# A change to a kernel

A Trainium2 kernel in Tile. Each change is traced through the code before it is run; then its result is given, and at the end why.

## The inputs

From the reference program:

~~~python
D_MODEL = 1024
BATCH = 1
SEQ = 256
DEPTH = 2
HEAD_DIM = 64
ROPE_THETA = 500000.0
ROT_DIM = HEAD_DIM // 4
BLOCK = 128
EPS = 1e-6
NEG = -1e30
DILATED_PATTERNS = ((128, 1), (512, 4), (2048, 16))
A_HEADS_PER_GROUP = 4
A_HEADS = A_HEADS_PER_GROUP * len(DILATED_PATTERNS)
A_WIDTH = A_HEADS * HEAD_DIM
A_OUT = A_HEADS_PER_GROUP * HEAD_DIM
B_HEADS = 4
B_QK_WIDTH = B_HEADS * 2 * HEAD_DIM
B_V_DIM = 2 * HEAD_DIM
B_V_WIDTH = B_HEADS * B_V_DIM
POOL_WINDOWS = (2, 4, 8, 16)
C_GROUPS = len(POOL_WINDOWS)
C_GROUP_DIM = 128
C_WIDTH = C_GROUPS * C_GROUP_DIM
N_BRANCH = 3
OFF_QA = 0
OFF_KA = OFF_QA + A_WIDTH
OFF_VA = OFF_KA + A_WIDTH
OFF_QB = OFF_VA + A_WIDTH
OFF_KB = OFF_QB + B_QK_WIDTH
OFF_VB = OFF_KB + B_QK_WIDTH
OFF_C = OFF_VB + B_V_WIDTH
OFF_G = OFF_C + C_WIDTH
IN_COLS = OFF_G + N_BRANCH * D_MODEL
D_FF = 3584
N_EXPERTS = 8
TOP_K = 2
N_DENSE = (DEPTH + 1) // 2
N_MOE = DEPTH // 2
kernel_name = "hybrid_dilated_diff_pool_moe_block"
~~~

The reference program's inputs, by name, type and shape:

~~~text
x: float32 [1, 256, 1024]
positions: int32 [1, 256]
norm1_g: float32 [2, 1024]
w_in: float32 [2, 1024, 7424]
b_gate: float32 [2, 3, 1024]
diff_lambda: float32 [2, 4, 64]
diff_subln_g: float32 [2, 128]
pool_w: float32 [2, 4, 128, 128]
pool_scale: float32 [2, 512]
w_proj_a: float32 [2, 256, 1024]
w_proj_b: float32 [2, 512, 1024]
w_proj_c: float32 [2, 512, 1024]
w_out: float32 [2, 1024, 1024]
norm2_g: float32 [2, 1024]
ffn_w_gate: float32 [1, 1024, 3584]
ffn_w_up: float32 [1, 1024, 3584]
ffn_w_down: float32 [1, 3584, 1024]
moe_router: float32 [1, 1024, 8]
moe_w_gate: float32 [1, 8, 1024, 3584]
moe_w_up: float32 [1, 8, 1024, 3584]
moe_w_down: float32 [1, 8, 3584, 1024]
final_norm_g: float32 [1024]
~~~

## The kernel

This version passes the check below. Parts that the changes do not touch are left out, as marked.

~~~python
import math
from contextlib import ExitStack
import numpy as np
import concourse.bass as bass
import concourse.tile as tile
from concourse import mybir
from concourse._compat import with_exitstack
F32 = mybir.dt.float32
F32R = mybir.dt.float32r
BF16 = mybir.dt.bfloat16
I32 = mybir.dt.int32
AF = mybir.ActivationFunctionType
OP = mybir.AluOpType
AX = mybir.AxisListType
T, DM, DEPTH, HD = 256, 1024, 2, 64
NT, KD = T // 128, DM // 128
EPS, NEG = 1e-6, -1e30
AH = 12
OFF_QA, OFF_KA, OFF_VA, OFF_QB, OFF_KB, OFF_VB, OFF_C, OFF_G = 0, 768, 1536, 2304, 2816, 3328, 3840, 4352
DFF, NE = 3584, 8
NBF = DFF // 512
POOL_WINDOWS = (2, 4, 8, 16)
DIL = ((128, 1), (512, 4), (2048, 16))
SCALE = HD ** -0.5
PI = math.pi
def _constants():
    parts, off = [], {}
    def put(name, a):
        off[name] = (sum(p.shape[1] for p in parts), a.shape[1])
        parts.append(np.ascontiguousarray(a, dtype=np.float32))
# ... lines 31 to 46 left out
    put("iota", np.tile(np.arange(1, 257), (128, 1)))
    put("tri", i[:, None] < i[None, :])
    put("low", np.tile((np.arange(NE)[None, :] < np.arange(NE)[:, None]).reshape(1, -1), (128, 1)))
    put("inv", np.tile(500000.0 ** (-np.arange(0, 16, 2) / 16.0), (128, 1)))
    return np.concatenate(parts, axis=1), off
def _two_pi_parts(n, bits):
    parts, rest = [], 2 * PI
    for _ in range(n):
        e = math.floor(math.log2(rest)) - bits + 1
        c = math.floor(rest / 2.0 ** e) * 2.0 ** e
        parts.append(c)
        rest -= c
    return parts + [rest]
class Cols:
    def __init__(self, pieces, per):
        self.pieces, self.per = pieces, per
    def at(self, k, i, n=128):
        return [a[:, k % self.per, i * n:(i + 1) * n] for a in self.pieces[k // self.per]]
    def dest(self, k, n, i):
        return [a[:, k % self.per:k % self.per + n, i * 128:(i + 1) * 128] for a in self.pieces[k // self.per]]
@with_exitstack
def trunk(ctx: ExitStack, tc: tile.TileContext, coff, cst, x, positions, norm1_g, w_in, b_gate, diff_lambda,
          diff_subln_g, pool_w, pool_scale, w_proj_a, w_proj_b, w_proj_c, w_out, norm2_g,
          ffn_w_gate, ffn_w_up, ffn_w_down, moe_router, moe_w_gate, moe_w_up, moe_w_down,
          final_norm_g, out, dbg=None):
    nc = tc.nc
    dbg = dbg or {}
    V, S, G, PE = nc.vector, nc.scalar, nc.gpsimd, nc.tensor
    WARM = (14, 10, 5, 8)
    RA, RB, WA, WB, LROPE, LC, TAB = 3, 3, 1, 2, 2, 2, 2
    CAPS = {"tmp": 4, "P": 6, "PT": 3, "A": 2, "B": 2}
    NRAW, NRAW2, NRAW3, NHALF = 3, 5, 5, 6
    cp = ctx.enter_context(tc.tile_pool(name="const", bufs=1))
    wp = ctx.enter_context(tc.tile_pool(name="weights", bufs=1))
    sp = ctx.enter_context(tc.tile_pool(name="state", bufs=1))
    pp = ctx.enter_context(tc.tile_pool(name="psum", bufs=4, space=bass.MemoryType.PSUM))
    ctx.enter_context(tc.manual_schedule())
    def acc():
        return pp.tile([128, 512], F32, tag="acc", name="acc")
    def tmp():
        return pp.tile([128, 512], F32, tag="tmp", name="tmp")
    plan, halves = [], []
    def use(src, fn):
        plan.append(("w", [len(raws)], fn))
        raws.append((src, src.shape[0] // 128, src.shape[1]))
        n = src.shape[0] * src.shape[1] // (128 * 1024)
        halves.extend((len(raws) - 1, h) for h in range(n))
        first.append(len(halves) - n)
    def use_group(srcs, fn):
        ids = []
        for s in srcs:
            use(s, None)
            ids += plan.pop()[1]
        plan.append(("g", ids, fn))
    def do(fn, *a):
        plan.append(("f", fn, a))
    raws, first = [], []
    raw_t, conv_t = {}, {}
    st = {"dma": 0, "conv": 0, "hi": 0, "rate": 2, "half": 0}
    rings = []
    def pump(limit=1 << 30):
        while st["dma"] < min(len(raws), limit):
            u = st["dma"]
            ring = next((q for q in rings if q[3] < q[2]), None)
            if ring is None:
                return
            ring[3] += 1
            src, nk, ncol = raws[u]
            r = ring[0].tile([128, 2048], F32, tag=ring[1], name=ring[1], bufs=ring[2])
            rk, sk = r[:, :nk * ncol].rearrange("p (k c) -> p k c", k=nk), src.rearrange("(k p) c -> p k c", p=128)
            for a, b in ((0, 2), (2, 4)) if limit == 1 else ((0, nk),):
                nc.sync.dma_start(rk[:, a:b], sk[:, a:b])
            raw_t[u] = (r, ring)
            st["dma"] += 1
    def convert_hi(upto):
        while st["hi"] < min(upto, len(halves)):
            u, h = halves[st["hi"]]
            hi = wp.tile([128, 1024], F32R, tag="wh", name="wh", bufs=NHALF)
            S.activation(hi, raw_t[u][0][:, h * 1024:(h + 1) * 1024], AF.Copy)
            conv_t[st["hi"]] = hi
            st["hi"] += 1
    def convert(upto):
        while st["conv"] < min(upto, len(halves)):
            j = st["conv"]
            u, h = halves[j]
            c = raws[u][2]
            convert_hi(j + 1)
            hi = conv_t[j]
            lo = wp.tile([128, 1024], F32R, tag="wl", name="wl", bufs=NHALF)
            V.tensor_tensor(lo, raw_t[u][0][:, h * 1024:(h + 1) * 1024], hi.bitcast(F32), op=OP.subtract)
            conv_t[j] = [t.rearrange("p (k c) -> p k c", c=c) for t in (hi, lo)]
            st["conv"] += 1
            if j + 1 == len(halves) or halves[j + 1][0] != u:
                raw_t.pop(u)[1][3] -= 1
                pump()
    bg = []
    def ready(lag=1, when=None, **holds):
        return lag, when, holds
    def add_bg(name, gen, prio=5):
        it = [name, gen, prio, 0, None, {}, {}]
        bg.append(it)
        bg.sort(key=lambda t: t[2])
        advance(it)
    def advance(it):
        it[5] = it[6]
        try:
            lag, when, holds = next(it[1]) or ready()
            it[3], it[4], it[6] = st["half"] + lag, when, holds
        except StopIteration:
            bg.remove(it)
    def allowed(it, rush=False):
        if it[4] is not None and not it[4]() or not rush and it[3] > st["half"]:
            return False
        return all(n + sum(o[5].get(k, 0) for o in bg if o is not it) <= CAPS[k] for k, n in it[6].items())
    def step_bg():
        st["half"] += 1
        n = st["rate"]
        for it in list(bg):
            if n and allowed(it):
                advance(it)
                n -= 1
    def pending(pre):
        return any(it[0].startswith(pre) for it in bg)
    def finish_bg(name=""):
        while pending(name):
            it = next((it for it in bg if it[0].startswith(name) and allowed(it, True)), None)
            if it is None:
                it = next(it for it in bg if allowed(it, True))
            advance(it)
            st["half"] += 1
    def run_plan():
        for op in plan:
            if op[0] == "f":
                op[1](*op[2])
                continue
            js = [j for u in op[1] for j in range(first[u], first[u + 1] if u + 1 < len(first) else len(halves))]
            if op[0] == "w":
                for h, j in enumerate(js):
                    convert(j + NHALF)
                    op[2](h, *conv_t.pop(j))
                    step_bg()
            else:
                def get(n):
                    convert(js[n] + 1)
                    return conv_t[js[n]]
                op[2](get, js[0])
                for j in js:
                    conv_t.pop(j)
                step_bg()
        for q in (plan, halves, raws, first):
            q.clear()
        st.update(dma=0, conv=0, hi=0)
    def mm3(ps, xh, xl, wh, wl, start, stop):
        PE.matmul(ps, xh, wl, start=start, stop=False)
        PE.matmul(ps, xh, wh, start=False, stop=False)
        PE.matmul(ps, xl, wh, start=False, stop=stop)
    def split(hi, lo, src, scale=None):
        if scale is None:
            S.activation(hi, src, AF.Copy)
            V.tensor_tensor(lo, src, hi.bitcast(F32), op=OP.subtract)
        else:
            S.activation(hi, src, AF.Copy, scale=scale)
            V.scalar_tensor_tensor(lo, src, scale, hi.bitcast(F32), op0=OP.mult, op1=OP.subtract)
    def const(name, lo=0, hi=None):
        o, n = coff[name]
        return cst[:, o + lo:o + (n if hi is None else hi)]
    def load_const(name, eng=None):
        t = cp.tile([128, coff[name][1]], F32, tag=name, name=name)
        nc.sync.dma_start(t, const(name))
        return t
    xt = [sp.tile([128, DM], F32, tag=f"x{i}", name=f"x{i}") for i in range(NT)]
    def bcast(src, n, tag, bufs=1, eng=None, pool=None):
        t = (pool or sp).tile([128, n], F32, tag=tag, name=tag, bufs=bufs)
        nc.sync.dma_start(t, bass.AP(tensor=src.tensor, offset=src.offset, ap=[[0, 128], [1, n]]))
        return t
    def gain(src, eng=None):
        return bcast(src, DM, "gain", eng=eng)
    junk = cp.tile([128, 256], BF16, tag="junk", name="junk")
    V.memset(junk, 0.0)
    def warm(n):
        p = tmp()
        for _ in range(2 * n):
            PE.matmul(p[:, :256], junk[:, :128], junk, start=True, stop=True)
    def small(n, name, dt=F32, bufs=2):
        return sp.tile([128, n], dt, tag=name, name=name, bufs=bufs)
    def rsqrt(ssq, n, mean, mul=1.0, step=lambda: None):
        v = small(n, f"rv{n}")
        V.tensor_scalar(v, ssq[:, 0:n], -0.5 / mean, -0.5 * EPS, op0=OP.mult, op1=OP.add)
# ... lines 235 to 249 left out
    def gained(i, n):
        if n == 0:
            st["y", i] = sp.tile([128, DM], F32, tag="nat", name="nat", bufs=2)
        c = slice(n * 512, (n + 1) * 512)
        V.tensor_tensor(st["y", i][:, c], xt[i][:, c], st["gb"][:, c], op=OP.mult)
    def add(i, n, ps):
        c = slice(n * 512, (n + 1) * 512)
        V.tensor_tensor(xt[i][:, c], xt[i][:, c], ps[n][i], op=OP.add)
    def squares(i, n):
        if (i, n) == (0, 0):
            st["ssq"] = small(2 * NT, "ssq")
            st["sq"] = tmp()
        S.activation(st["sq"], xt[i][:, n * 512:(n + 1) * 512], AF.Square,
                     accum_out=st["ssq"][:, n * 2 + i:n * 2 + i + 1])
    def inv_rms(step=lambda: None):
        q = st["ssq"]
        V.tensor_tensor(q[:, 0:2], q[:, 0:2], q[:, 2:4], op=OP.add)
        step()
        st["r"] = rsqrt(q, NT, DM, step=step)
    def of(r, i):
        return r[:, i:i + 1]
    def transposed(y, i, dst, k0, scale=None, bank=tmp):
        p = bank()
        for k in range(4):
            PE.transpose(p[:, k * 128:(k + 1) * 128], y[:, k * 128:(k + 1) * 128], ident)
        n = min(4, dst.per)
        for k in range(0, 4, n):
            hi, lo = dst.dest(k0 + k, n, i)
            split(hi, lo, p[:, k * 128:(k + n) * 128].rearrange("p (k t) -> p k t", k=n), scale)
    def new_hT():
        return Cols([[sp.tile([128, KD, T], F32R, tag=t, name=t) for t in ("hTh", "hTl")]], KD)
    def pieces(pool, tag, bufs, n):
        return Cols([[pool.tile([128, 2, T], F32R, tag=tag, name="cols", bufs=bufs) for _ in range(2)]
                     for _ in range(n // 2)], 2)
    def begin_T(i, bank=tmp, halves=(0, 1)):
        if i == 0:
            st["hT"] = st["new"]()
        for h in halves:
            transposed(st["y", i][:, h * 512:(h + 1) * 512], i, st["hT"], h * 4, bank=bank)
    def last_group(ps, mm, route=False):
        def fn(get, j):
            hs = [get(n) for n in range(4)]
            convert(j + 5)
            for n in range(2):
                mm(0, n, hs)
            for n in range(2):
                add(0, n, ps)
                gained(0, n)
            convert(j + 6)
            mm(1, 0, hs)
            add(1, 0, ps)
            gained(1, 0)
            begin_T(0)
            if route:
                for n in range(2):
                    squares(0, n)
                squares(1, 0)
                convert_hi(j + 7)
            else:
                convert(j + 7)
            mm(1, 1, hs)
            add(1, 1, ps)
            gained(1, 1)
            if route:
                squares(1, 1)
                begin_T(1, halves=(0,))
            else:
                convert(j + 8)
        return fn
    def table(func):
        t = small(1, "table")
        S.activation(t, ident[:, 0:1], func)
    def first_group(ps, bank, start=False, func=None):
        def mm(i, hs, k, last=False):
            group_mm(ps[i], st["hT"], hs, k * 2, i, k == 0, last)
        def fn(get, j):
            if start:
                hs = [get(n) for n in range(2)]
                mm(0, hs, 0)
                for n in range(2):
                    gained(1, n)
                begin_T(1, bank)
                mm(1, hs, 0)
                hs = [get(n) for n in range(2, 4)]
                mm(0, hs, 2, True)
                convert(j + 5)
                for i in range(NT):
                    for n in range(2):
                        squares(i, n)
                mm(1, hs, 2, True)
            else:
                hs = [get(n) for n in range(3)]
                mm(0, hs, 0)
                hs += [get(3)]
                begin_T(1, bank)
                mm(0, hs[3:], 3, True)
                convert(j + 6)
                for i in range(NT):
                    for n in range(2):
                        squares(i, n)
                mm(1, hs, 0, True)
            if func is not None:
                table(func)
            inv_rms()
            convert(j + 9)
        return fn
    def group_mm(ps, hT, hs, k0, i, start, stop):
        k = k0
        nk = sum(h[0].shape[1] for h in hs)
        for hi, lo in hs:
            for kk in range(hi.shape[1]):
                xh, xl = hT.at(k, i)
                mm3(ps, xh, xl, hi[:, kk], lo[:, kk], start and k == k0, stop and k == k0 + nk - 1)
                k += 1
    trig = {}
    def rope_tables():
# ... lines 366 to 368 left out
        a = cp.tile([128, NT, 8], F32, tag="ang", name="ang")
        for i in range(NT):
            V.tensor_scalar(a[:, i], inv, pos[:, i:i + 1], None, op0=OP.mult)
        n = cp.tile([128, NT, 8], F32, tag="angn", name="angn")
        ni = cp.tile([128, NT, 8], I32, tag="angi", name="angi")
# ... lines 374 to 383 left out
        for nm, sc in (("sin", 1.0), ("half", 0.5)):
            trig[nm] = cp.tile([128, NT, 8], F32, tag=nm, name=nm)
            S.activation(trig[nm], a, AF.Sin, scale=sc)
        yield
        c = cp.tile([128, NT, 8], F32, tag="cos", name="cos")
# ... lines 389 to 391 left out
    def rope(z):
        for i in range(NT):
            zz = z[:, i].rearrange("p (h d) -> p h d", d=HD)
            x1, x2 = zz[:, :, 0:8], zz[:, :, 8:16]
            c = trig["cos"][:, i:i + 1].to_broadcast([128, 8, 8])
            s = trig["sin"][:, i:i + 1].to_broadcast([128, 8, 8])
            t = [mpa.tile([128, 8, 8], F32, tag=f"rt{j}", name=f"rt{j}") for j in range(4)]
            V.tensor_tensor(t[0], x1, c, op=OP.mult)
# ... lines 400 to 404 left out
    def mixer(l):
        L = {}
        lam_init = 0.8 - 0.6 * math.exp(-0.3 * l)
        def mt(shape, tag, bufs=1, dt=F32):
            return (mp if tag in ("qk", "gate") else mpa).tile(shape, dt, tag=tag, name=tag, bufs=bufs)
        def loads():
            if l == 0:
                for g in range(4):
                    nc.sync.dma_start(masks[g], const(f"mask{g}"))
            st["gb"] = gain(norm2_g[l])
            L["pw"] = mt([128, 4, 128], "pw")
            nc.sync.dma_start(L["pw"], pool_w[l].rearrange("g c e -> c g e"))
            L["ps"] = mt([128, 4], "ps")
            for g in range(4):
                nc.sync.dma_start(L["ps"][:, g:g + 1], pool_scale[l, g * 128:(g + 1) * 128].rearrange("(p o) -> p o", o=1))
            L["sg"] = mt([128, 1], "sg")
            nc.sync.dma_start(L["sg"], diff_subln_g[l].rearrange("(p o) -> p o", o=1))
            L["dl"] = bcast(diff_lambda[l].rearrange("a d -> (a d)"), 256, "dl", pool=mpa)
        def lam():
# ... lines 424 to 436 left out
        def z_block(c, n, evac):
            state = {}
            def half(h, hi, lo):
                if h == 0:
                    state["ps"] = [acc(), acc()]
                hT = L["hT"]
                nk = hi.shape[1]
                k0 = state.get("k", 0)
                state["k"] = k0 + nk
                for i in range(NT):
                    group_mm(state["ps"][i][:, :n], hT, [(hi, lo)], k0, i, k0 == 0, k0 + nk == KD)
            def fn(h, hi, lo):
                if "n" not in state:
                    half(0, hi, lo)
                else:
                    half(1, hi, lo)
                state["n"] = 1
                if state["k"] == KD:
                    evac([p[:, :n] for p in state["ps"]])
            if c == 0:
                ps = [None, None]
                def start():
                    ps[:] = [acc(), acc()]
                do(start)
                use_group([w_in[l, kk * 512:(kk + 1) * 512, c:c + n] for kk in range(2)], first_group(ps, tmp, l == 0))
                do(lambda: L.update(hT=st["hT"], r=st["r"]))
                do(lambda: evac(ps))
                return
            for kk in ((0, 1) if n == 512 else (None,)):
                use(w_in[l, kk * 512:(kk + 1) * 512, c:c + n] if kk is not None else w_in[l, :, c:c + n], fn)
        def to_sbuf(dst, ps):
            for i, (d, p) in enumerate(zip(dst, ps)):
                S.activation(d, p, AF.Copy, scale=of(L["r"], i))
        def ev_qk(key, nb):
            def f(ps):
                if L.get("rope", 0) >= 2:
                    finish_bg(f"rope{L['rope'] - 2}")
                z = mt([128, NT, 512], "zq", 2)
                to_sbuf([z[:, 0], z[:, 1]], ps)
                add_bg(f"rope{L.get('rope', 0)}", rope_T(key, nb, z), 1)
                L["rope"] = L.get("rope", 0) + 1
            return f
        def rope_T(key, nb, z):
            yield ready(0, lambda: not pending("tables"))
            rope(z)
            yield ready(LROPE, tmp=1)
# ... lines 483 to 494 left out
        def ev_nat(key, w, c0=0):
            def f(ps):
                if key not in L:
                    if key == "zc":
                        finish_bg("rope3")
                    L[key] = mt([128, NT, w], "zq", 2) if key == "zc" else mt([128, NT, w], key)
                n = ps[0].shape[1]
                to_sbuf([L[key][:, i, c0:c0 + n] for i in range(NT)], ps)
            return f
        def scores(qt, kt, par):
            r = slice(par * 64, par * 64 + 64)
            p = tmp()
            PE.matmul(p[:, 0:128], qt[r, 0:128], kt[r, 0:128], start=True, stop=True)
            PE.matmul(p[:, 128:384], qt[r, 128:256], kt[r, 0:256], start=True, stop=True)
            return p
        def mask_max(p, mask, m0, m1):
            P = mt([128, 384], "P", 6)
            for a, b, m in ((0, 128, m0), (128, 384, m1)):
                V.tensor_tensor_reduce(P[:, a:b], p[:, a:b], mask[:, a:b], 1.0, -3.0e38,
                                       op0=OP.add, op1=OP.max, accum_out=m)
            return P
        def exps(P, nm, ls):
            for (a, b), n_, s_ in zip(((0, 128), (128, 384)), nm, ls):
                S.activation(P[:, a:b], P[:, a:b], AF.Exp, bias=n_, scale=SCALE, accum_out=s_)
        def transpose3(P):
            p = tmp()
            for j in range(3):
                PE.transpose(p[:, j * 128:(j + 1) * 128], P[:, j * 128:(j + 1) * 128], ident)
            return p
        def evac3(p):
            t = mt([128, 384], "PT", 3)
            S.activation(t, p[:, :384], AF.Copy)
            return t
        def attn_a(h):
            yield ready(0, lambda: len(L.get("qa", [])) == 6, tmp=3, A=1)
            pr, par = divmod(h, 2)
            if h == 0:
# ... lines 532 to 539 left out
            P = [mask_max(ps[g], masks[g], m[:, g:g + 1], m[:, 3 + g:4 + g]) for g in range(3)]
            m3 = m.rearrange("p (i g) -> p i g", g=3)
            M = small(2, "aM")
# ... lines 543 to 545 left out
            d = small(6, "ad")
            V.tensor_tensor(d.rearrange("p (i g) -> p i g", g=3), m3, M[:, :, None].to_broadcast([128, 2, 3]), op=OP.subtract)
            yield ready(1, P=3, A=1)
            ls = small(6, "al")
# ... lines 550 to 563 left out
            V.tensor_tensor(c.rearrange("p (i g) -> p i g", g=3), e.rearrange("p (i g) -> p i g", g=3),
                            den[:, :, None].to_broadcast([128, 2, 3]), op=OP.mult)
            yield ready(1, tmp=1, A=1)
            o = tmp()
# ... lines 568 to 583 left out
        def attn_a_tail():
            yield ready(1, lambda: not any(pending(f"A{h}") for h in range(4)), tmp=1)
            L["outA"] = pieces(mp, "qk", 10, 2)
            p = tmp()
            for k in range(2):
                for i in range(NT):
                    PE.transpose(p[:, k * 256 + i * 128:k * 256 + (i + 1) * 128],
                                 L["oa"][:, i, k * 128:(k + 1) * 128], ident)
            yield ready()
            split(*L["outA"].pieces[0], p.rearrange("p (k t) -> p k t", k=2))
        def pool_c():
# ... lines 595 to 599 left out
            for g2 in range(2):
                p = tmp()
                for j in range(2):
# ... lines 603 to 606 left out
                    PE.matmul(p[:, j * 256 + 128:j * 256 + 256], cc[0], b[:, 128:256], start=True, stop=False)
                    PE.matmul(p[:, j * 256 + 128:j * 256 + 256], cc[1], b[:, 256:384], start=False, stop=True)
                yield ready()
                d = mt([128, 512], "gate", 12)
# ... lines 611 to 613 left out
                for j in range(2):
                    g = g2 * 2 + j
                    PE.matmul(p[:, j * 256:(j + 1) * 256], L["pw"][:, g], d[:, j * 256:(j + 1) * 256], start=True, stop=True)
                yield ready(1, lambda: L["nA"] == 4)
                hi, lo = pieces(mp, "qk", 10, 2).pieces[0]
                L["outC"].pieces.append([hi, lo])
                for j in range(2):
                    g = g2 * 2 + j
                    split(hi[:, j], lo[:, j], p[:, j * 256:(j + 1) * 256], L["ps"][:, g:g + 1])
                if g2 == 0:
                    yield ready(tmp=1)
        def attn_b(h):
            yield ready(0, lambda: not pending("rope"), tmp=2, B=1)
            if "ob" not in L:
                L["ob"] = mt([128, NT, 512], "zq", 2)
# ... lines 629 to 633 left out
            P = [mask_max(ps[c], masks[3], m[:, 2 * c:2 * c + 1], m[:, 2 * c + 1:2 * c + 2]) for c in range(2)]
# ... lines 635 to 656 left out
            v = L["vb"][:, :, h * 128:(h + 1) * 128]
            PE.matmul(o[:, 0:128], pt[:, 0:128], v[:, 0], start=True, stop=True)
            PE.matmul(o[:, 128:256], pt[:, 128:256], v[:, 0], start=True, stop=False)
            PE.matmul(o[:, 128:256], pt[:, 256:384], v[:, 1], start=False, stop=True)
            yield ready()
            S.activation(L["ob"][:, :, h * 128:(h + 1) * 128], o[:, :256].rearrange("p (i d) -> p i d", i=2), AF.Copy)
        def attn_b_tail():
            yield ready(1, lambda: not any(pending(f"B{h}") for h in range(4)))
            ssq = small(8, "bssq")
            scr = mt([128, 128], "bscr")
# ... lines 667 to 673 left out
            for i in range(NT):
                o = L["ob"][:, i].rearrange("p (h d) -> p h d", h=4)
                V.tensor_tensor(o, o, r[:, i * 4:i * 4 + 4][:, :, None].to_broadcast([128, 4, 128]), op=OP.mult)
            yield ready(1, tmp=1)
            L["outB"] = pieces(mp, "qk", 10, 4)
            for b in range(2):
# ... lines 680 to 684 left out
                yield ready()
                split(*L["outB"].pieces[b], p.rearrange("p (j t) -> p j t", j=2), L["sg"])
                if b == 0:
                    yield ready(tmp=1)
        def bias_load(n, g):
            L["bias", n, g] = bcast(b_gate[l, g, n * 512:(n + 1) * 512], 512, "bias", 2, pool=mp)
        def ev_gate(n, g):
            def f(ps):
                for i in range(NT):
                    t = mt([128, 512], "gate", 12)
                    V.scalar_tensor_tensor(t, ps[i], of(L["r"], i), L["bias", n, g], op0=OP.mult, op1=OP.add)
                    S.activation(t, t, AF.Tanh, scale=0.5)
                    L["gate", n, g, i] = t
            return f
        def proj(n, g, w, key, alloc, mid=None):
            state = {"k": 0}
            nk = w.shape[1] // 128
            def fn(h, hi, lo):
                if h == 0:
                    state["ps"] = [alloc(), alloc()]
                for i in range(NT):
                    for kk in range(hi.shape[1]):
                        k = state["k"] + kk
                        xh, xl = L[key].at(k, i)
                        mm3(state["ps"][i], xh, xl, hi[:, kk], lo[:, kk], k == 0, k == nk - 1)
                state["k"] += hi.shape[1]
                if state["k"] < nk:
                    if mid is not None:
                        mid[0](*mid[1:])
                    return
                for i in range(NT):
                    t = L["gate", n, g, i]
                    if g == 2:
                        if n == 0:
                            L["mix", i] = sp.tile([128, DM], F32, tag="nat", name="nat", bufs=2)
                        V.scalar_tensor_tensor(L["mix", i][:, n * 512:(n + 1) * 512], t, 1.0, state["ps"][i],
                                               op0=OP.add, op1=OP.mult)
                    else:
                        V.scalar_tensor_tensor(t, t, 1.0, state["ps"][i], op0=OP.add, op1=OP.mult)
                        mx = L["mix", i][:, n * 512:(n + 1) * 512]
                        V.tensor_tensor(mx, mx, t, op=OP.add)
            use(w[l, :, n * 512:(n + 1) * 512], fn)
        def mixT(n):
            if n == 0:
                L["mT"] = new_hT()
            for i in range(NT):
                transposed(L["mix", i][:, n * 512:(n + 1) * 512], i, L["mT"], n * 4, 0.5)
        for b in range(3):
            z_block(b * 512, 512, ev_qk("qa", b))
            if b == 0:
                do(loads)
                do(lambda: add_bg("lam", lam(), 1))
                if l == DEPTH - 1:
                    do(router_loads)
# ... lines 739 to 742 left out
        def start_a():
            for h in range(4):
                add_bg(f"A{h}", attn_a(h), 3)
            add_bg("Atail", attn_a_tail(), 3)
            st["rate"] = RA
        def start_b():
            for h in range(4):
                add_bg(f"B{h}", attn_b(h), 4)
            add_bg("Btail", attn_b_tail(), 4)
            st["rate"] = RB
# ... lines 753 to 756 left out
        z_block(OFF_C, 512, ev_nat("zc", 512))
        do(lambda: add_bg("C", pool_c(), 2))
        do(start_b)
        order = [(n, g) for n in range(2) for g in (2, 0, 1)]
# ... lines 761 to 779 left out
        W = {}
        def out_fn(kk, n):
            def fn(h, hi, lo):
                if kk == 0 and h == 0:
                    W[n] = [acc(), acc()]
                for i in range(NT):
                    group_mm(W[n][i], L["mT"], [(hi, lo)], kk * 4 + h * 2, i, kk == 0 and h == 0, False)
            return fn
        use(ws[0:512, 0:512], out_fn(0, 0))
        do(mixT, 1)
        use(ws[0:512, 512:1024], out_fn(0, 1))
        Wp = [None, None]
        do(lambda: Wp.__setitem__(slice(0, 2), [W[0], W[1]]))
        if l == 0:
            do(lambda: st.update(new=lambda: pieces(mp, "qk", 10, KD)))
        def mm(i, n, hs):
            group_mm(Wp[n][i], L["mT"], hs[2 * n:2 * n + 2], 4, i, False, True)
        use_group([ws[512:1024, n * 512:(n + 1) * 512] for n in range(2)], last_group(Wp, mm, l == DEPTH - 1))
    def ffn(wg, wu, wd):
        F = {}
        def gate_up(key, w, b, mid=None):
            state = {"k": 0}
            def fn(h, hi, lo):
                if state["k"] == 0:
                    F[key] = [tmp(), tmp()]
                k0 = state["k"]
                for i in range(NT):
                    group_mm(F[key][i], st["hT"], [(hi, lo)], k0, i, k0 == 0, k0 + 2 == KD)
                state["k"] += 2
            for kk in range(2):
                use(w[kk * 512:(kk + 1) * 512, b * 512:(b + 1) * 512], fn)
                if kk == 0 and mid is not None:
                    do(*mid)
        def act(b):
            F["a"] = []
            for i in range(NT):
                s = mp.tile([128, 512], F32, tag="gate", name="gate", bufs=12)
                S.activation(s, F["g"][i], AF.Silu, scale=of(st["r"], i))
                a = mp.tile([128, 512], F32, tag="gate", name="gate", bufs=12)
                V.scalar_tensor_tensor(a, F["u"][i], of(st["r"], i), s, op0=OP.mult, op1=OP.mult)
                F["a"].append(a)
        def aT(b):
            F["aT", b] = pieces(mp, "gate", 12, 4)
            for i in range(NT):
                transposed(F["a"][i], i, F["aT", b], 0)
        def down(b, mid=None):
            for n in range(2):
                if n and mid is not None:
                    do(*mid)
                def fn(h, hi, lo, n=n):
                    if b == 0 and h == 0:
                        F["y", n] = [acc(), acc()]
                    for i in range(NT):
                        group_mm(F["y", n][i], F["aT", b], [(hi, lo)], h * 2, i, b == 0 and h == 0, False)
                use(wd[b * 512:(b + 1) * 512, n * 512:(n + 1) * 512], fn)
        gs = [None, None]
        def start():
            F["g"] = [tmp(), tmp()]
            gs[:] = F["g"]
        do(start)
        use_group([wg[kk * 512:(kk + 1) * 512, 0:512] for kk in range(2)], first_group(gs, acc, func=AF.Silu))
        for b in range(NBF):
            if b == 1:
                do(lambda: st.update(gb=gain(norm1_g[1])))
            if b:
                gate_up("g", wg, b, (aT, b - 1))
            gate_up("u", wu, b)
            do(act, b)
            if b:
                down(b - 1, (aT, b) if b == NBF - 1 else None)
        b = NBF - 1
        Y = [None, None]
        do(lambda: Y.__setitem__(slice(0, 2), [F["y", 0], F["y", 1]]))
        do(lambda: st.update(new=new_hT))
        def mm(i, n, hs):
            group_mm(Y[n][i], F["aT", b], hs[2 * n:2 * n + 2], 0, i, False, True)
        use_group([wd[b * 512:(b + 1) * 512, n * 512:(n + 1) * 512] for n in range(2)], last_group(Y, mm))
    def router_loads():
        R["wr"] = small(KD * NE, "wr", bufs=1)
        nc.sync.dma_start(R["wr"].rearrange("p (k e) -> p k e", e=NE), moe_router[0].rearrange("(k p) e -> p k e", p=128))
        for n in ("tri", "low", "iota"):
            R[n] = load_const(n)
    def router_consts():
        R["r"] = cp.tile([128, KD, 2, NE], F32R, tag="rr", name="rr")
        split(R["r"][:, :, 0], R["r"][:, :, 1], R["wr"].rearrange("p (k e) -> p k e", e=NE))
        tri = cp.tile([128, 128], BF16, tag="trib", name="trib")
        V.tensor_copy(tri, R["tri"])
        R["tri"] = tri
        R["one"] = cp.tile([128, 128], BF16, tag="oneb", name="oneb")
        V.memset(R["one"], 1.0)
    def open_ring():
        mpa_cm.__exit__(None, None, None)
        E["cm1"] = tc.tile_pool(name="ring", bufs=1, side="right")
        rings.append([E["cm1"].__enter__(), "raw2", NRAW2, 0])
        pump()
    def open_moe():
        mp_cm.__exit__(None, None, None)
        E["cm"] = tc.tile_pool(name="moe", bufs=1)
        E["p"] = E["cm"].__enter__()
        hT = Cols([[E["p"].tile([128, KD, T], F32R, tag="raw3", name="h2T", bufs=NRAW3) for _ in range(2)]], KD)
        st["new"] = lambda: hT
        E["ring"] = [E["p"], "raw3", NRAW3, 2]
        rings.append(E["ring"])
        pump()
    def route():
        low, trib, oneb = R["low"], R["tri"], R["one"]
        selb = ep.tile([128, NT, NE], BF16, tag="selb", name="selb")
        gate = ep.tile([128, NT, NE], F32, tag="gates", name="gates")
        posm = ep.tile([128, NT, NE], F32, tag="posm", name="posm")
        sel, lg, rank = (ep.tile([128, NT, NE], F32, tag=n, name=n) for n in ("sel", "lg", "rank"))
        lgp = tmp()
        def logits(i):
            for k in range(KD):
                for j, x in enumerate(st["hT"].at(k, i)):
                    PE.matmul(lgp[:, i * 16:i * 16 + 16], x, R["r"][:, k].rearrange("p a e -> p (a e)"),
                              start=k == 0 and j == 0, stop=k == KD - 1 and j == 1)
        def top2():
            p = lgp[:, :NT * 16].rearrange("p (i a e) -> p i a e", i=NT, a=2)
            V.tensor_copy(lg, p[:, :, 0])
            yield
            V.tensor_tensor(lg, lg, p[:, :, 1], op=OP.add)
            yield
            rows = lg[:, :, None, :].to_broadcast([128, NT, NE, NE])
            cols = lg[:, :, :, None].to_broadcast([128, NT, NE, NE])
            gt = ep.tile([128, NT, NE, NE], F32, tag="gt", name="gt")
            ge = ep.tile([128, NT, NE, NE], F32, tag="ge", name="ge")
            V.tensor_tensor(ge, rows, cols, op=OP.is_equal)
            V.tensor_tensor(gt, rows, cols, op=OP.is_gt)
            for i in range(NT):
                V.tensor_tensor(ge[:, i], ge[:, i], low.rearrange("p (a b) -> p a b", a=NE), op=OP.mult)
            yield
            V.tensor_tensor(gt, gt, ge, op=OP.add)
            yield
            V.tensor_reduce(rank, gt, axis=AX.X, op=OP.add)
            yield
            V.tensor_scalar(selb, rank, 1.5, None, op0=OP.is_lt)
            yield
            V.tensor_copy(sel, selb)
        logits(0)
        begin_T(1, halves=(1,))
        logits(1)
        warm(WARM[1])
        convert(st["hi"])
        E["ring"][3] -= 2
        chain = top2()
        inv_rms(lambda: next(chain, None))
        for _ in chain:
            pass
        pos_p = tmp()
        cnt_p = tmp()
        PE.matmul(pos_p[:, 0:NE], trib, selb[:, 0], start=True, stop=True)
        PE.matmul(pos_p[:, NE:2 * NE], oneb, selb[:, 0], start=True, stop=False)
        PE.matmul(pos_p[:, NE:2 * NE], trib, selb[:, 1], start=False, stop=True)
        PE.matmul(cnt_p[:, 0:NE], oneb, selb[:, 0], start=True, stop=False)
        PE.matmul(cnt_p[:, 0:NE], oneb, selb[:, 1], start=False, stop=True)
        warm(WARM[2])
        V.scalar_tensor_tensor(posm.rearrange("p i e -> p (i e)"), pos_p[:, :NT * NE], 1.0,
                               sel.rearrange("p i e -> p (i e)"), op0=OP.add, op1=OP.mult)
        R["h"] = [st["y", i] for i in range(NT)]
        R["gate"], R["posm"], R["lg"], R["sel"], R["r"] = gate, posm, lg, sel, st["r"]
        R["cntp"] = cnt_p
    def scale_h():
        for i in range(NT):
            for n in range(2):
                y = R["h"][i][:, n * 512:(n + 1) * 512]
                S.activation(y, y, AF.Copy, scale=of(R["r"], i))
                yield
        st["gb"] = gain(final_norm_g)
    def count():
        mx = small(1, "cmax", bufs=1)
        V.tensor_reduce(mx, R["cntp"][:, 0:NE], axis=AX.X, op=OP.max)
        R["cnt"] = small(1, "cnti", I32, bufs=1)
        V.tensor_copy(R["cnt"], mx)
    def gates():
        lg, sel, gate, r = R["lg"], R["sel"], R["gate"], R["r"]
        m = small(NT, "gm")
        V.tensor_reduce(m, lg, axis=AX.X, op=OP.max)
        V.scalar_tensor_tensor(m, m, -1.0, r[:, 0:NT], op0=OP.mult, op1=OP.mult)
        yield
        ex = small(NT * NE, "gex").rearrange("p (i e) -> p i e", i=NT)
        for i in range(NT):
            S.activation(ex[:, i], lg[:, i], AF.Exp, bias=of(m, i), scale=of(r, i))
        table(AF.Silu)
        yield
        V.tensor_tensor(ex, ex, sel, op=OP.mult)
        d = small(NT, "gd")
        V.tensor_reduce(d, ex, axis=AX.X, op=OP.add)
        V.reciprocal(d, d)
        V.tensor_tensor(gate, ex, d[:, :, None].to_broadcast([128, NT, NE]), op=OP.mult)
    def moe(base, wg, wu, wd):
        def one_hot(e, r=None):
            X = R.setdefault(e, {}) if r is None and base == 0 and e == 0 else R.update({e: {}}) or R[e]
            X["P"] = [ep.tile([128, 128], F32, tag=f"P{i}", name=f"P{i}") for i in range(NT)]
            for i in range(NT):
                args = (None, OP.is_equal) if r is None else (of(r, i), OP.is_equal, OP.mult)
                V.tensor_scalar(X["P"][i], R["iota"][:, base:base + 128], R["posm"][:, i, e:e + 1], *args)
        def gather(e):
            X = R[e]
            xg = sp.tile([128, 2, KD, 128], F32R, tag="hTh", name="xg")
            X["xg"] = Cols([[xg[:, 0], xg[:, 1]]], KD)
            for q in range(2):
                p = tmp()
                for k in range(4):
                    kk = q * 4 + k
                    for i in range(NT):
                        PE.matmul(p[:, k * 128:(k + 1) * 128], R["h"][i][:, kk * 128:(kk + 1) * 128], X["P"][i],
                                  start=i == 0, stop=i == NT - 1)
                split(xg[:, 0, q * 4:q * 4 + 4], xg[:, 1, q * 4:q * 4 + 4], p.rearrange("p (k s) -> p k s", k=4))
        def slots2(e):
            yield ready(1, lambda: not pending("gates"), tmp=2)
            X = R[e]
            p = tmp()
# ... lines 992 to 997 left out
            X["PT"] = ep.tile([128, T], F32R, tag="PT", name="PT")
# ... lines 999 to 1001 left out
        def gate_up(e, key, w, b, mid=None):
            state = {"k": 0}
            def fn(h, hi, lo):
                X = R[e]
                if state["k"] == 0:
                    X[key] = tmp()
                k0 = state["k"]
                group_mm(X[key], X["xg"], [(hi, lo)], k0, 0, k0 == 0, k0 + 2 == KD)
                state["k"] += 2
            for kk in range(2):
# ... lines 1012 to 1014 left out
        def act(e, b):
            X = R[e]
            s = ep.tile([128, 512], F32, tag="s", name="s", bufs=1)
            S.activation(s, X["g"], AF.Silu)
            V.tensor_tensor(s, s, X["u"], op=OP.mult)
            X["a"] = s
        def aT(e, b):
            X = R[e]
            X["aT", b] = Cols([[ep.tile([128, 4, 128], F32R, tag=f"aT{j}", name=f"aT{j}", bufs=2) for j in range(2)]], 4)
            transposed(X["a"], 0, X["aT", b], 0)
        def down(e, b, mid=None):
            for n in range(2):
                if n and mid is not None:
                    do(*mid)
                def fn(h, hi, lo, n=n):
                    X = R[e]
                    if b == 0 and h == 0:
                        X["y", n] = acc()
                    group_mm(X["y", n], X["aT", b], [(hi, lo)], h * 2, 0, b == 0 and h == 0, b == NBF - 1 and h == 1)
                use(wd[e, b * 512:(b + 1) * 512, n * 512:(n + 1) * 512], fn)
        def scale(e, n):
            X = R[e]
            if n == 0:
                ys = sp.tile([128, 2, 2, 512], F32R, tag="hTl", name="ys")
                X["ys"] = [ys[:, 0], ys[:, 1]]
            split(X["ys"][0][:, n], X["ys"][1][:, n], X["y", n], X["sg"])
        def scatter(e, n, i):
            X = R[e]
            p = tmp()
            for j in range(2):
                PE.matmul(p, X["PT"][:, i * 128:(i + 1) * 128], X["ys"][j][:, n], start=j == 0, stop=j == 1)
            V.tensor_tensor(xt[i][:, n * 512:(n + 1) * 512], xt[i][:, n * 512:(n + 1) * 512], p, op=OP.add)
        def combine(e):
            for n in range(2):
                scale(e, n)
                yield
            for n in range(2):
                for i in range(NT):
                    yield
                    scatter(e, n, i)
        def last_half(e, n):
            for i in range(NT):
                scatter(e, n, i)
        here = len(halves)
        do(lambda: one_hot(0, R["r"] if base == 0 else None))
        do(gather, 0)
        if base == 0:
            do(one_hot, 0)
            do(lambda: convert(here + NHALF))
            do(lambda: add_bg("gates", gates()))
            do(lambda: add_bg("h2", scale_h(), 4))
            do(count)
        seq = [(e, b) for e in range(NE) for b in range(NBF)]
        for j, (e, b) in enumerate(seq):
            gate_up(e, "g", wg[e], b, (aT, *seq[j - 1]) if j else None)
            gate_up(e, "u", wu[e], b)
            do(act, e, b)
            if b == 4:
                do(lambda e=e: add_bg("slots", slots2(e)))
            more = e + 1 < NE
            if b == NBF - 2 and more:
                do(one_hot, e + 1)
            if j:
                down(*seq[j - 1], (gather, e + 1) if b == NBF - 1 and more else None)
                if b == 0:
                    do(lambda e=e: add_bg(f"S{e}", combine(e - 1)))
                if b == 3:
                    do(finish_bg)
        do(aT, *seq[-1])
        e = NE - 1
        down(*seq[-1], (scale, e, 0))
        do(last_half, e, 0)
        do(scale, e, 1)
        do(last_half, e, 1)
    mp_cm = tc.tile_pool(name="mix", bufs=1)
    mp = mp_cm.__enter__()
    mpa_cm = tc.tile_pool(name="attn", bufs=1, side="right")
    mpa = mpa_cm.__enter__()
    masks = []
    for g in range(4):
        masks.append(mpa.tile([128, 384], F32, tag=f"mask{g}", name=f"mask{g}"))
    R, E = {}, {}
    class Late:
        def __getattr__(self, n):
            return getattr(E["p"], n)
    ep = Late()
    def begin():
        warm(WARM[0])
        for n in range(2):
            gained(0, n)
        st.update(new=new_hT)
        begin_T(0)
        warm(WARM[3])
        add_bg("tables", rope_tables(), 0)
    do(begin)
    mixer(0)
    ffn(ffn_w_gate[0], ffn_w_up[0], ffn_w_down[0])
    mixer(1)
    do(route)
    moe(0, moe_w_gate[0], moe_w_up[0], moe_w_down[0])
    rings.append([wp, "raw", NRAW, 0])
    nc.sync.dma_start(xt[0], x[0, 0:128])
    ident = load_const("ident", nc.sync)
    st["gb"] = gain(norm1_g[0], nc.sync)
    pump(1)
    nc.sync.dma_start(xt[1], x[0, 128:256])
    inv = load_const("inv")
    posi = cp.tile([128, NT], I32, tag="posi", name="posi")
    for i in range(NT):
        nc.sync.dma_start(posi[:, i:i + 1], positions[0, i * 128:(i + 1) * 128].rearrange("(p o) -> p o", o=1))
    pump()
    run_plan()
    most = nc.values_load(R["cnt"][0:1, 0:1], min_val=0, max_val=T)
    with tc.If(most > 128):
        moe(128, moe_w_gate[0], moe_w_up[0], moe_w_down[0])
        pump()
        run_plan()
    ssq = small(2 * NT, "fssq", bufs=1)
    ys = [sp.tile([128, DM], F32, tag="nat", name="nat", bufs=2) for _ in range(NT)]
    for n in range(2):
        c = slice(n * 512, (n + 1) * 512)
        S.activation(ys[0][:, c], xt[0][:, c], AF.Square, accum_out=ssq[:, n * 2:n * 2 + 1])
        V.tensor_tensor_reduce(ys[1][:, c], xt[1][:, c], xt[1][:, c], 1.0, 0.0, op0=OP.mult, op1=OP.add,
                               accum_out=ssq[:, n * 2 + 1:n * 2 + 2])
    V.tensor_tensor(ssq[:, 0:2], ssq[:, 0:2], ssq[:, 2:4], op=OP.add)
    r = rsqrt(ssq, NT, DM)
    for i in range(NT):
        for n in range(2):
            c = slice(n * 512, (n + 1) * 512)
            V.scalar_tensor_tensor(ys[i][:, c], xt[i][:, c], r[:, i:i + 1], st["gb"][:, c], op0=OP.mult, op1=OP.mult)
            nc.sync.dma_start(out[0, i * 128:(i + 1) * 128, c], ys[i][:, c])
    E["cm1"].__exit__(None, None, None)
    E["cm"].__exit__(None, None, None)
_INS = ["x", "positions", "norm1_g", "w_in", "b_gate", "diff_lambda", "diff_subln_g", "pool_w", "pool_scale",
        "w_proj_a", "w_proj_b", "w_proj_c", "w_out", "norm2_g", "ffn_w_gate", "ffn_w_up", "ffn_w_down",
        "moe_router", "moe_w_gate", "moe_w_up", "moe_w_down", "final_norm_g"]
def kernel(**inputs):
    import concourse.bacc as bacc
    from concourse.bass_utils import run_bass_kernel_spmd
    nc = bacc.Bacc("TRN2", target_bir_lowering=False, num_devices=1)
    arrays, args = {}, []
    cst, coff = _constants()
    for name in _INS:
        a = np.ascontiguousarray(inputs[name])
        arrays[f"in_{name}"] = a
        args.append(nc.dram_tensor(f"in_{name}", a.shape, mybir.dt.from_np(a.dtype), kind="ExternalInput").ap())
    arrays["in_const"] = cst
    c = nc.dram_tensor("in_const", cst.shape, mybir.dt.from_np(cst.dtype), kind="ExternalInput").ap()
    args.append(nc.dram_tensor("out_x", (1, T, DM), F32, kind="ExternalOutput").ap())
# ... lines 1164 to 1168 left out
~~~

## The check

Each version is built for the chip and then run in the instruction-level simulator with its race detector on. The run must end, and the outputs must be finite and agree with the reference within bounds. A version can fail by a data race, a semaphore race, a deadlock, NaN or inf, wrong values, a read of memory that it has not written, or a refusal by the build. The simulator fills memory that was never written with NaN and refuses most reads of bytes that still belong to an earlier tile. Tile gives a tile its slot at its first write; tiles of one tag take their slots in the order in which the code first writes them, while other ready work may be reordered; a deadlock over slots is found when the kernel is built.

## Change 1, to the kernel above

~~~diff
--- before.py
+++ after.py
@@ -281,11 +281,11 @@
     def pieces(pool, tag, bufs, n):
         return Cols([[pool.tile([128, 2, T], F32R, tag=tag, name="cols", bufs=bufs) for _ in range(2)]
                      for _ in range(n // 2)], 2)
-    def begin_T(i, bank=tmp, halves=(0, 1)):
+    def begin_T(i, bank=tmp, halves=(0, 1), raw=False):
         if i == 0:
             st["hT"] = st["new"]()
         for h in halves:
-            transposed(st["y", i][:, h * 512:(h + 1) * 512], i, st["hT"], h * 4, bank=bank)
+            transposed((xt[i] if raw else st["y", i])[:, h * 512:(h + 1) * 512], i, st["hT"], h * 4, bank=bank)
     def last_group(ps, mm, route=False):
         def fn(get, j):
             hs = [get(n) for n in range(4)]
@@ -299,7 +299,7 @@
             mm(1, 0, hs)
             add(1, 0, ps)
             gained(1, 0)
-            begin_T(0)
+            begin_T(0, raw=route)
             if route:
                 for n in range(2):
                     squares(0, n)
@@ -309,11 +309,11 @@
                 convert(j + 7)
             mm(1, 1, hs)
             add(1, 1, ps)
-            gained(1, 1)
             if route:
                 squares(1, 1)
-                begin_T(1, halves=(0,))
+                begin_T(1, halves=(0,), raw=True)
             else:
+                gained(1, 1)
                 convert(j + 8)
         return fn
     def table(func):
@@ -857,11 +857,16 @@
     def router_loads():
         R["wr"] = small(KD * NE, "wr", bufs=1)
         nc.sync.dma_start(R["wr"].rearrange("p (k e) -> p k e", e=NE), moe_router[0].rearrange("(k p) e -> p k e", p=128))
+        R["g"] = small(KD, "gT", bufs=1)
+        for k in range(KD):
+            nc.sync.dma_start(R["g"][:, k:k + 1], norm2_g[1, k * 128:(k + 1) * 128].rearrange("(p o) -> p o", o=1))
         for n in ("tri", "low", "iota"):
             R[n] = load_const(n)
     def router_consts():
         R["r"] = cp.tile([128, KD, 2, NE], F32R, tag="rr", name="rr")
-        split(R["r"][:, :, 0], R["r"][:, :, 1], R["wr"].rearrange("p (k e) -> p k e", e=NE))
+        w = R["wr"].rearrange("p (k e) -> p k e", e=NE)
+        V.tensor_tensor(w, w, R["g"][:, :, None].to_broadcast([128, KD, NE]), op=OP.mult)
+        split(R["r"][:, :, 0], R["r"][:, :, 1], w)
         tri = cp.tile([128, 128], BF16, tag="trib", name="trib")
         V.tensor_copy(tri, R["tri"])
         R["tri"] = tri
@@ -916,7 +921,8 @@
             yield
             V.tensor_copy(sel, selb)
         logits(0)
-        begin_T(1, halves=(1,))
+        begin_T(1, halves=(1,), raw=True)
+        gained(1, 1)
         logits(1)
         warm(WARM[1])
         convert(st["hi"])
@@ -933,6 +939,7 @@
         PE.matmul(cnt_p[:, 0:NE], oneb, selb[:, 0], start=True, stop=False)
         PE.matmul(cnt_p[:, 0:NE], oneb, selb[:, 1], start=False, stop=True)
         warm(WARM[2])
+        convert_hi(st["hi"] + 6)
         V.scalar_tensor_tensor(posm.rearrange("p i e -> p (i e)"), pos_p[:, :NT * NE], 1.0,
                                sel.rearrange("p i e -> p (i e)"), op0=OP.add, op1=OP.mult)
         R["h"] = [st["y", i] for i in range(NT)]
@@ -1057,6 +1064,8 @@
                 scatter(e, n, i)
         here = len(halves)
         do(lambda: one_hot(0, R["r"] if base == 0 else None))
+        if base == 0:
+            do(lambda: convert(here + NHALF - 1))
         do(gather, 0)
         if base == 0:
             do(one_hot, 0)
~~~

### Trace

1. The diff, hunk by hunk:
 - `begin_T` gains `raw`, which picks `xt[i]` over `st["y", i]` as the transpose source. It touches `tmp` banks and `st["hT"]`.
 - `last_group` passes `raw=route`. On the route path `gained(1, 1)` leaves it.
 - `router_loads` adds `R["g"]`, tag `gT`, [128, 8], with eight DMAs.
 - `router_consts` multiplies `R["wr"]` by `R["g"]` in place before `split`.
 - `route` transposes raw `xt[1]`, half 1, then calls `gained(1, 1)`.
 - `route` adds `convert_hi(st["hi"] + 6)`, touching tag `wh` (6 bufs), `raw_t` and `conv_t`.
 - `moe` adds `convert(here + NHALF - 1)` before `gather` when base is 0, touching tags `wh` and `wl`.

2. Does anything but the router read the now ungained `st["hT"]`? After `do(route)`, `gather` reads `R["h"][i]`, which is `st["y", i]`, and the MoE `gate_up` reads `X["xg"]`. Only `logits` reads this `hT`. The FFN path enters `last_group` with `route=False`, so it still transposes gained data. `first_group` calls `begin_T(1, bank)` with `raw` False. No consumer is left with the wrong scaling.

3. Are the raw sources complete when transposed? `add(0, n, ps)` runs for n = 0, 1 before `begin_T(0, raw=route)`. `add(1, 0, ps)` precedes half 0 of tile 1, and `add(1, 1, ps)` precedes half 1 inside `route`. The transposes read fp32 SBUF and write fp32 PSUM, as before. The later `scatter` writes to `xt` follow in program order and are tracked as write-after-read.

4. Is `st["y", 1]` columns 512:1024 written before `gather`? `gained(1, 1)` now stands after `begin_T(1, halves=(1,), raw=True)` and before `R["h"] = [st["y", i] ...]`. `st["gb"]` is still `gain(norm2_g[1])`, because `scale_h` replaces it only later. The write is in time and uses the right gain.

5. Does the folded gain have the right layout? `R["g"][p, k]` holds `norm2_g[1, k*128+p]`. `wr[p, k, e]` comes from `"(k p) e -> p k e"`, so it holds row k*128+p. The transposed `xt` puts column k*128+p on partition p of block k. The product x·(g·w) equals (x·g)·w up to fp32 rounding, and the hi/lo split still follows the multiply. Both VectorE inputs are full-height SBUF tiles starting at partition 0. `R` has no other string key `"g"`; `X["g"]` lives in `R[e]`. The call site of `router_consts` is left out, so its place after the loads is not visible. The growth is one tiny tile; no space sum is called for.

6. Now the converter counters. Let j be the first half of the last group of `mixer(1)`. The group holds two 512×512 raws. Each gives 512*512/131072 = 2 halves, so it is j..j+3, and `here = len(halves)` in `moe` is j+4. The preceding `"w"` half j-1 ran `convert(j - 1 + 6)`, leaving `conv` and `hi` at j+5 with halves j..j+4 live: five tiles of `wh`. In `last_group`, `convert(j + 5)` does nothing, `convert(j + 6)` makes half j+5, and `convert_hi(j + 7)` makes the hi part of j+6. That seventh tile takes a slot of half j, whose last readers, `mm(0, 0, hs)` and `mm(1, 0, hs)`, are already issued. This agrees with NHALF = 6.

7. After the group, halves j..j+3 are popped and have no further readers. In `route`, `convert(st["hi"])` brings `conv` to j+7 = here+3. The live `wh` tiles are here, here+1 and here+2: three slots held, three reclaimable from j+1, j+2 and j+3.

8. The added `convert_hi(st["hi"] + 6)` therefore runs to here+9, making hi tiles for here+3 through here+8:
 - here+3, here+4 and here+5 take the three reclaimable slots; six tiles are now live.
 - here+6 has no free slot. The oldest holder is `here`.
 - here+7 and here+8 would need those of here+1 and here+2.
 `min(upto, len(halves))` does not cut this short, since the MoE adds hundreds of halves. Missing raw data does not stop it either: with two halves per raw (the MoE `use` line is omitted), here+8 is in the fifth MoE raw. The rings offer 3 + 5 + 3 places even with `hT` counted as two, provided the omitted calls opened both rings.

9. Could the slot of half `here` be freed by something issued earlier? Its hi tile is read by the `V.tensor_tensor` in `convert`, already done, and by the first expert's `gate_up`: `group_mm(X[key], X["xg"], [(hi, lo)], ...)`. That stands in the plan after `route`, `one_hot` and `gather`. `X["xg"]` is written by `split` in `gather`, whose first instruction is `S.activation(hi, src, AF.Copy)` on ScalarE. The blocked instruction is also a ScalarE activation, issued earlier. As long as ScalarE keeps its instructions in code order, the gather's split cannot pass it.
 The cycle is: hi of here+6 waits for release of hi of `here`; that release waits for the gate matmuls; they wait for `xg`; `xg` waits for a ScalarE copy behind the hi of here+6.

10. Might the scheduler move the blocked activation later? The kernel enters `tc.manual_schedule()`, and its exact behaviour is not printed. The code counts halves tightly against NHALF everywhere, which fits emission in code order. Freely reordered ready work could escape the cycle, so a small doubt remains.

11. Does the new `convert(here + NHALF - 1)` help or harm? It asks for lo parts up to here+4, at most five live `wl` tiles, and the later `convert(here + NHALF)` gives six. Both stay within `wl`'s six slots. Neither consumes a `wh` tile, so neither releases the slot step 8 needs. Had the hi work stopped at here+6, the counts would have matched.

12. Weighing: the raw transpose, the gain folding and the moved `gained(1, 1)` are sound on the printed lines. The one fault is the hi prefetch, three tiles beyond the six slots of `wh`, with the release depending on later work on the same engine. Under code order it is met on every schedule, before numbers can matter. The forecast is a deadlock over slots, found when the kernel is built.

Verdict before the run: it deadlocks (chance of passing: 8 in 100).

### Result

The version deadlocked.

~~~text
DeadlockException: Deadlock detected!
Tile wh_6735 (needed by I-6736, InstActivation from kernel.py::125) is waiting for a slot of tag 'wh' (without tag= or offset=, a tile's tag is its name) of pool 'weights' (bufs=6); all of that tag's slots are held by wh_6506, wh_6551, wh_6591, wh_6729, wh_6731, wh_6733.
Tile raw2_6785 (needed by I-6786, InstDMACopy from kernel.py::118) is waiting for a slot of tag 'raw2' (without tag= or offset=, a tile's tag is its name) of pool 'ring' (bufs=5); all of that tag's slots are held by raw2_6324, raw2_6326, raw2_6490, raw2_6555, raw2_6748.
If the tiles on a line above must be live at the same time, raise bufs= for their tag or give some of them another tag.
  line 1173, in kernel: with tile.TileContext(nc) as tc:
~~~

## Trying a fix

Steps 8 and 9 found it. wh_6735 is the hi tile of here+6, wanted by I-6736 (kernel.py::125). Holders wh_6506, wh_6551, wh_6591 belong to here to here+2; wh_6729, wh_6731, wh_6733 to here+3 to here+5. The repair must prefetch three tiles. raw2_6785 is likely a consequence.

~~~diff
--- before.py
+++ after.py
@@ -940,5 +940,5 @@
         PE.matmul(cnt_p[:, 0:NE], oneb, selb[:, 1], start=False, stop=True)
         warm(WARM[2])
-        convert_hi(st["hi"] + 6)
+        convert_hi(st["hi"] + 3)
         V.scalar_tensor_tensor(posm.rearrange("p i e -> p (i e)"), pos_p[:, :NT * NE], 1.0,
                                sel.rearrange("p i e -> p (i e)"), op0=OP.add, op1=OP.mult)
~~~

The prefetch now ends at here+6 exclusive, so `wh` holds exactly its six slots until the gate matmuls release half `here`. Both converts around `gather` need only those hi tiles and at most six `wl` tiles. `pump` returns a raw place only after its hi and lo readers are issued, so the raw2 wait should clear. The remaining risk is a fault hidden so far: router values, where the folded gain rounds differently, or the unseen place of `router_consts`. That risk looks small. Chance of passing: 89 in 100.

The patched version passed the check.

The run confirms that three hi tiles fit and that the `raw2` wait goes too, which was only read as "likely". It tested neither the added `convert` nor the gain folding alone, and the patched version was not run on a chip. "The repair must prefetch three tiles" is too strong: three is the most that fits, and fewer also stay within six slots. It is also not `pump` that returns a raw place: `convert` does, with `raw_t.pop(u)[1][3] -= 1`, and the `pump()` after it only takes a free place. The patch cures the fault and gives up three of six prefetched tiles.

## Why change 1 failed

The rule, from the code and the message: tiles of a tag whose last read is still to come, the waiting one included, may not exceed its `bufs` when the release depends on the waiting instruction, here through ScalarE's code order under `manual_schedule()`. Before the change, nothing past here+2 was converted until `gather` had issued its `split`, and `convert(here + NHALF)` then bounded the hi tiles by the consumer's own index, at exactly six.

On a chip. The build stops while the instructions are being ordered, so no program exists and nothing reaches a chip.

The trace in hindsight. The forecast was right, by the right cause. Steps 6, 8 and 9 decided it, and they hold.

Step 10's doubt, that ready work might be reordered out of the cycle under `manual_schedule()`, is settled: the build found no such order. Step 8 leaned on the left-out `use` line in `gate_up` and on unseen calls that open the rings. Step 5 left open where `router_consts` is called. The pass of the patched version, which keeps the gain folding and raw transposes, supports steps 2 to 5.

To carry over. When a prefetch is added between a group and its next consumer, count the tiles already converted whose last read is still to come plus those requested against the tag's `bufs`; bound the call by the next consumer's index, or recount any offset from a counter that already runs ahead.
